# A change to a kernel

A Trainium2 kernel in raw Bass. Each change is traced through the code before it is run; then its result is given, and at the end why.

## The inputs

From the reference program:

~~~python
D_MODEL = 1024
BATCH = 1
SEQ = 256
DEPTH = 1
GLA_HEADS = 4
GLA_DK = 128
GLA_DV = 256
GLA_RANK = 16
GLA_TAU = 16.0
GLA_CHUNK = 64
GLA_QK = GLA_HEADS * GLA_DK
GLA_V = GLA_HEADS * GLA_DV
SGU_GROUPS = 8
SGU_CH = D_MODEL // SGU_GROUPS
SGU_W = SGU_GROUPS * SGU_CH
SGU_CHUNK = 128
PEER_HEADS = 8
PEER_NKEYS = 128
PEER_NEXP = PEER_NKEYS * PEER_NKEYS
PEER_DQ = 256
PEER_TOPK = 16
PEER_BLOCK = 128
EPS = 1e-6
IN_SIZES = (GLA_QK, GLA_QK, GLA_V, GLA_V, GLA_RANK, SGU_W, SGU_W, D_MODEL, D_MODEL)
IN_WIDTH = sum(IN_SIZES)
IN_SPLITS = [int(s) for s in np.cumsum(IN_SIZES)[:-1]]
DEPTH_2 = 2
GRID_W = 64
CTX_LEN = 256
ROPE_THETA = 10000.0
Q_BLOCK = 128
MLA_HEADS = 4
MLA_Q_RANK = 256
MLA_KV_RANK = 128
MLA_NOPE = 64
MLA_ROPE = 32
MLA_V = 64
DIFF_HEADS = 4
DIFF_QK = 32
DIFF_V = 2 * DIFF_QK
GQA_HEADS = 8
GQA_KV_HEADS = 2
GQA_DIM = 64
GQA_GROUP = GQA_HEADS // GQA_KV_HEADS
MIX_WIDTH = MLA_HEADS * MLA_V + DIFF_HEADS * DIFF_V + GQA_HEADS * GQA_DIM
def setup_inputs(seed=0):
    out = dict(first_inputs(seed))
    for name, value in second_inputs(seed + 1).items():
        if name != "x":
            out[name + "_2"] = value
    return out
def setup_inputs(seed=0):
    import zlib
    import numpy as np
    out = dict(_drawn_inputs(seed))
    spreads = {}
    factors = {'b_ada': 4.124,
     'norm1_w': 8.0,
     'w_alpha_up': 2.741,
     'b_alpha': 8.0,
     'gla_norm_w': 8.0,
     'sgu_ln_w': 8.0,
     'sgu_ln_b': 8.0,
     'sgu_b': 8.0,
     'norm2_w': 8.0,
     'peer_w_q': 8.0,
     'peer_keys1': 8.0,
     'peer_keys2': 8.0,
     'peer_down': 8.0,
     'peer_up': 8.0,
     'final_norm_w': 2.899,
     'g_attn_pre_2': 2.919,
     'g_mla_q_2': 8.0,
     'g_mla_kv_2': 6.572,
     'lambda_q2_2': 4.18,
     'lambda_k2_2': 7.059,
     'g_diff_sub_2': 24.616,
     'g_gqa_q_2': 8.0,
     'g_gqa_k_2': 8.0,
     'g_ffn_post_2': 2.893,
     'g_attn_post_2': 4.615,
     'lambda_q1_2': 8.0,
     'lambda_k1_2': 8.0}
    for name, (base, spread) in spreads.items():
        noise = np.random.default_rng([zlib.crc32(name.encode()), seed]).standard_normal(out[name].shape)
        drawn = base * np.exp(spread * noise) if base else spread * noise
        out[name] = __import__('jax').numpy.asarray(drawn.astype(out[name].dtype))
    for name, factor in factors.items():
        out[name] = (out[name] * factor).astype(out[name].dtype)
    return out
~~~

## The kernel

This version passes the check below. Parts that the changes do not touch are left out, as marked.

~~~python
from contextlib import ExitStack
import numpy as np
import concourse.bass as bass
from concourse import mybir
ALU = mybir.AluOpType
ACT = mybir.ActivationFunctionType
AX = mybir.AxisListType
F32 = mybir.dt.float32
F32R = mybir.dt.float32r
U32 = mybir.dt.uint32
P = 128
EPS = 1e-6
D = 1024
NEG = -3.0e38
LAM_INIT = [0.8 - 0.6 * float(np.exp(-0.3 * l)) for l in range(2)]
SCALES = [1.0 / float(np.sqrt(96.0)), 1.0 / float(np.sqrt(32.0)), 1.0 / 8.0]
# ... lines 17 to 20 left out
COLS = {}
# ... lines 22 to 29 left out
CONS = {}
_n = 0
for _name, _w in [("ident", 128), ("iota", 128), ("cosS", 32), ("sinS", 32), ("cosL", 64), ("sinL", 64), ("sel", 2)]:
    CONS[_name] = (_n, _w)
    _n += _w
NCON = _n
# ... lines 36 to 41 stand in the diff
    def __init__(self, sems):
        self.sem = sems
        self.ops = {e: [] for e in ENGINES + ("sp",)}
        self.count = {e: 0 for e in ENGINES}
        self.seen = {e: {} for e in self.ops}
        self.vals = {}
        self.thread = Thread("start")
        self.clock = 0.0
    def wait(self, eng, tokens):
        for t in tokens:
            if t is None:
                continue
            if isinstance(t, list):
# ... lines 55 to 57 left out
            if self.seen[eng].get(name, 0) < val:
                self.seen[eng][name] = val
                self.ops[eng].append(("w", sem, val))
    def put(self, eng, fn, waits, mark=True):
        self.wait(eng, self.thread.pend.pop(eng, []))
        self.wait(eng, waits)
        if not mark:
            self.ops[eng].append(("i", fn, None, 0))
            return None
        self.count[eng] += 1
        self.ops[eng].append(("i", fn, self.sem[eng], 1))
        t = (eng, self.sem[eng], self.count[eng])
        self.thread.last[eng] = t
        return t
    def latest(self, eng):
        return (eng, self.sem[eng], self.count[eng]) if self.count[eng] else None
    def dma(self, eng, out, in_, name, sem, waits):
        self.wait(eng, self.thread.pend.pop("dma", []))
        self.wait(eng, waits)
        self.vals[name] = self.vals.get(name, 0) + 16
        self.ops[eng].append(("i", lambda e: e.dma_start(out, in_), sem, 16))
        return (name, sem, self.vals[name])
    def barrier(self):
        now = list(self.thread.last.values())
        for e in ENGINES + ("dma",):
            self.thread.pend[e] = now + self.thread.pend.get(e, [])
def interleave(q, threads, flags, locks):
    outer = q.thread
    def step(t):
        q.thread = t
        try:
            said = next(t.steps)
        except StopIteration:
            t.over = True
            return
        t.need = None
        if isinstance(said, tuple):
            t.need = said
        else:
            t.ready = q.clock + said
    def blocked(t):
        if t.need is None:
            return False
        kind, key = t.need
# ... lines 102 to 112 stand in the diff
        now = [t for t in free if t.ready <= q.clock]
# ... lines 114 to 120 stand in the diff
    q.thread = outer
def program(nc, dram, out_d, xs_d, order):
    used = []
    with ExitStack() as st:
# ... lines 125 to 127 left out
        Q = Queues(sems)
        def mm(out, lhsT, rhs, start, stop, *w, mark=False, passes=4):
# ... lines 130 to 133 left out
            return Q.put("pe", lambda e: e.matmul(out, lhsT, rhs, start=start, stop=stop, skip_group_check=True),
# ... lines 135 to 138 left out
        def own(eng, link):
            return Q.latest(eng) if link else None
        def act(out, in_, func, *w, bias=0.0, scale=1.0, accum=None, link=True):
            w = [own("act", link), list(w)]
            if accum is None:
                return Q.put("act", lambda e: e.activation(out, in_, func, bias=bias, scale=scale), w)
            return Q.put("act", lambda e: e.activation(out, in_, func, bias=bias, scale=scale, accum_out=accum), w)
        def tt(out, a, b, op, *w, eng="dve", link=True):
            return Q.put(eng, lambda e: e.tensor_tensor(out, a, b, op), [own(eng, link), list(w)])
        def ts(out, a, s1, s2, op0, op1, *w, link=True):
            if op1 is None:
                return Q.put("dve", lambda e: e.tensor_scalar(out, a, s1, None, op0), [own("dve", link), list(w)])
            return Q.put("dve", lambda e: e.tensor_scalar(out, a, s1, s2, op0, op1), [own("dve", link), list(w)])
        def stt(out, a, s, b, op0, op1, *w, link=True):
            return Q.put("dve", lambda e: e.scalar_tensor_tensor(out=out, in0=a, scalar=s, in1=b, op0=op0, op1=op1),
                         [own("dve", link), list(w)])
# ... lines 155 to 158 left out
        def rsum(out, a, op, *w, link=True):
            return Q.put("dve", lambda e: e.tensor_reduce(out, a, AX.X, op), [own("dve", link), list(w)])
# ... lines 161 to 170 left out
        CS = sb("CS", 48, F32R)
        cols, cons = sb("cols", NCOL), sb("cons", NCON)
        MOD, AB, ST = sb("MOD", 240), sb("AB", 176), sb("ST", 320)
        TMP = sb("TMP", 2816)
# ... lines 175 to 181 left out
        def v2(ap, a):
            return ap.rearrange("p (a b) -> p a b", a=a)
        H1 = (v2(HH[:, :], 8), v2(HL[:, :], 8))
        col = {n: cols[:, o:o + w] for n, (o, w) in COLS.items()}
# ... lines 186 to 241 left out
        rots = {}
# ... lines 243 to 251 left out
        def use_banks(s):
            rots[Q.thread.name] = [s, 0]
        heaps = {}
        def alloc(words):
            h = heaps[Q.thread.name]
            a = h["n"]
            h["n"] += words
            assert h["n"] <= h["end"], (Q.thread.name, h["n"] - h["start"], h["end"] - h["start"])
            return h["in"][:, a:a + words]
# ... lines 261 to 269 left out
        def stats(n):
            b = 160 if Q.thread.name in ("B", "C") else 0
            a = stat["n"].get(b, 0)
            if a + n > 160:
                a = 0
            stat["n"][b] = a + n
            return ST[:, b + a:b + a + n]
        def rstd(ss, n, width, *w):
            a, y, r, out = stats(n), stats(n), stats(n), stats(n)
            t = ts(a, ss, 1.0 / width, EPS, ALU.mult, ALU.add, *w)
            t = act(y, a, ACT.Sqrt, t)
            recip(r, y, t)
            tt(y, r, r, ALU.mult)
            stt(y, y, -0.5, a, ALU.mult, ALU.mult)
            t = stt(out, y, 1.5, r, ALU.add, ALU.mult)
            return out, t
        def sumsq(src3, ss, junk, *w):
            for i in range(2):
                t = act(junk, src3[:, i, :], ACT.Square, *w, accum=ss[:, i:i + 1])
            return t
# ... lines 290 to 294 left out
        def norm_T(x3, A, B, xn, ht, H, *w, tx=None):
# ... lines 296 to 300 left out
            for i in range(2):
# ... lines 302 to 304 left out
                for k0 in (0, 4):
# ... lines 306 to 309 left out
                    for k in range(4):
# ... lines 311 to 314 left out
                        else:
                            u = act(ht3[:, k, c], b.ap[:, k * P:(k + 1) * P], ACT.Identity, t, scale=A[:, q],
                                    bias=B[:, q], link=False)
# ... lines 318 to 337 left out
        def tok(keys, H, b, n, *w):
            first = True
            for c, key in enumerate(keys):
                ch = Chunk(key)
                wp = (v2(ch.hi, 4), v2(ch.lo, 4))
                for i in range(2):
                    for k in range(4):
                        hs = [h[:, 4 * c + k, i * P:(i + 1) * P] for h in H]
                        for m, (x, y) in enumerate(pairs(hs, [q[:, k, :] for q in wp])):
                            last = i == 1 and k == 3 and m == 2
                            t = mm(b.ap[:, i * n:(i + 1) * n], x, y, first, c == 1 and k == 3 and m == 2, b.free,
                                   ch.t, *w, mark=last, passes=1)
                            first = False
# ... lines 351 to 372 left out
        flags = {}
        scope = ExitStack()
        EXT = sb("EXT", 4096, where=scope)
        X = EXT[:, 0:2048]
# ... lines 377 to 383 left out
        c1 = CS[:, 0:16].rearrange("p (k m) -> p k m", m=2)
        c2 = CS[:, 16:48].rearrange("p (k s m) -> p s k m", s=2, m=2)
        s3 = v2(sil[:, 8:24], 2)
        cp(c1[:, :, 0], sil[:, 0:8], t)
# ... lines 388 to 397 stand in the diff
                    for k in range(2):
                        x = cs[:, (2 * c + k) * m:(2 * c + k + 1) * m]
                        for n, y in enumerate((ch.hi, ch.lo)):
                            last = k == 1 and n == 1
                            t = mm(b.ap[0:m, :], x, y[:, k * 512:(k + 1) * 512], c == 0 and k == 0 and n == 0,
                                   c == 3 and last, b.free, ch.t, t_cs, mark=last, passes=1)
                    ch.done(t)
# ... lines 405 to 411 stand in the diff
                b = Bank()
                for n in range(4):
                    t = mm(b.ap[:, n * ns:(n + 1) * ns], row[0:m, n * P:(n + 1) * P], con["sel"][0:m, 0:ns], True,
                           True, b.free, u, t_cons, mark=(n == 3))
                rowb["free"][z] = t
                d = v2(dst, ns)[:, :, 4 * g:4 * g + 4]
                t = tt(d, b.ap[:, 0:4 * ns].rearrange("p (n s) -> p s n", s=ns),
                       bias[:, 4 * g:4 * g + 4].unsqueeze(1).to_broadcast([P, ns, 4]), ALU.add, t, link=False)
                b.done(t)
                flags[name + ("t",)] = t
        def affine_cols(n, w, scale, *wt):
# ... lines 423 to 446 stand in the diff
            nonlocal t_x
            use_banks([0, 1, 2, 3, 4, 5])
            heap(R, 0, 28640)
            big, ht = EXT[:, 2048:4096], alloc(2048)
            tx = norm(X3, big, ht, t_x)
            yield from ada(("ada",), CS[:, 0:16], 1, range(0, 4), col["b_ada"], MOD[:, 0:48])
            A1, t_A1 = affine_cols(0, col["norm1"], MOD[:, 8:16], flags[("ada", "t")])
            t_h = yield from norm_T(X3, A1, MOD[:, 0:8], big, ht, H1, t_cons, t_A1, tx=tx)
            HT3 = v2(ht, 8)
            qT, kT, vt = alloc(1024), alloc(1024), alloc(2048)
# ... lines 457 to 459 left out
            gws, lnw, lnb = alloc(1024), alloc(1024), alloc(1024)
            t_rows = [load("row", d, dram["rows"][o:o + 1024].partition_broadcast(P))
# ... lines 462 to 465 left out
            msk = alloc(256)
            t_msk = Q.put("pool", lambda e: e.memset(msk, 1.0), [])
            t_msk = Q.put("pool", lambda e: e.memset(msk.rearrange("p (a b) -> p a b", b=64)[:, :, 0:1], 0.0),
# ... lines 469 to 475 left out
            for j in range(4):
# ... lines 477 to 479 left out
                dst = (qT if j < 2 else kT)[:, (j % 2) * 512:(j % 2) * 512 + 512]
                t_qk = cp(dst, b.ap, t, eng="act", link=False)
                b.done(t_qk)
                yield 0.0
            z, la, Gc, eA = alloc(1024), alloc(1024), alloc(1024), alloc(1024)
            for j in range(2):
                b = Bank()
                for i in range(2):
                    h = 2 * j + i
                    t = mm(b.ap[:, i * 256:i * 256 + 256], wau[0:16, h * P:(h + 1) * P], alrT[0:16, :], True, True,
                           b.free, t_wau, t_alr, mark=(i == 1))
                for i in range(2):
                    h = 2 * j + i
# ... lines 493 to 515 stand in the diff
                    t = act(v2(dst, 2)[:, :, j * 256:(j + 1) * 256], v2(b.ap, 2), func, t, link=False)
                    b.done(t)
                    flags["ev"] = t
                return evac
# ... lines 520 to 537 stand in the diff
            for i in range(2):
                b = Bank()
                for h in range(4):
                    t = tr(b.ap[:, h * P:(h + 1) * P], kt[:, h * 256 + i * P:h * 256 + (i + 1) * P], ident, b.free,
                           t_ktail, mark=(h == 3))
                t = cp(ktT[:, i * 512:(i + 1) * 512], b.ap, t, eng="act", link=False)
                b.done(t)
                t_ktT.append(t)
            AT = alloc(1024)
            t_AT = []
            for i in range(2):
                b = Bank()
                for h in range(4):
                    s = slice(h * 256 + i * P, h * 256 + (i + 1) * P)
                    t = mm(b.ap[:, h * P:(h + 1) * P], ki[:, s], qd[:, s], True, True, b.free, t_qd, mark=(h == 3))
# ... lines 553 to 559 left out
            for c in range(3):
                rows = slice(64 * (c % 2), 64 * (c % 2) + 64)
                for j in range(2):
                    b = Bank()
                    for i in range(2):
                        h = 2 * j + i
                        t = mm(b.ap[:, i * 256:(i + 1) * 256], ktT4[rows, c // 2, h, :],
                               vt3[rows, c // 2, h * 256:(h + 1) * 256], True, True, b.free, t_ktT[c // 2], t_v,
                               mark=(i == 1))
                    for i in range(2):
                        h = 2 * j + i
                        d = S[c][:, h * 256:(h + 1) * 256]
                        if c == 0:
                            u = cp(d, b.ap[:, i * 256:(i + 1) * 256], t, link=False)
                        else:
                            u = stt(d, S[c - 1][:, h * 256:(h + 1) * 256], egl[:, 4 * h + c:4 * h + c + 1],
# ... lines 576 to 585 stand in the diff
                    b = Bank()
                    for m in range(2):
                        h = 2 * j + m
                        oc = slice(m * 256, (m + 1) * 256)
                        t = mm(b.ap[:, oc], AT[:, i * 512 + h * P:i * 512 + (h + 1) * P],
                               vt3[:, i, h * 256:(h + 1) * 256], True, False, b.free, t_AT[i], t_v)
                        for c in (2 * i, 2 * i + 1):
                            if c == 0:
                                continue
                            r = slice(64 * (c % 2), 64 * (c % 2) + 64)
                            t = mm(b.ap[r, oc], qd[:, h * 256 + c * 64:h * 256 + c * 64 + 64],
                                   S[c - 1][:, h * 256:(h + 1) * 256], False, c % 2 == 1, t_S[c],
                                   mark=(c % 2 == 1 and m == 1))
                    dst = o[:, i * 1024 + j * 512:i * 1024 + (j + 1) * 512]
                    t = cp(dst, b.ap, t, link=False)
                    b.done(t)
                    for m in range(2):
                        n = i * 4 + 2 * j + m
                        t_o = act(xn[:, m * 256:(m + 1) * 256], dst[:, m * 256:(m + 1) * 256], ACT.Square, t,
                                  accum=so[:, n:n + 1])
            ro, t_ro = rstd(so, 8, 256, t_o)
            for n in range(8):
                s = slice(n * 256, (n + 1) * 256)
# ... lines 609 to 628 stand in the diff
                    for m in range(4):
                        g = 4 * j + m
                        t = mm(b.ap[:, m * P:(m + 1) * P], sgw[:, g * P:(g + 1) * P], sv3[:, i, g * P:(g + 1) * P],
                               True, True, b.free, t_sgw, t_ln, mark=(m == 3))
                    for m in range(4):
                        g = 4 * j + m
                        d = v2(su, 2)[:, i, g * P:(g + 1) * P]
                        t_s = stt(d, b.ap[:, m * P:(m + 1) * P], col["sgu_b"][:, g:g + 1], d, ALU.add, ALU.mult, t,
                                  t_su, link=False)
                    b.done(t_s)
            def evac_gate(dst, func, *w):
                def evac(j, b, t):
                    tmp = xn[:, (j % 2) * 512:(j % 2) * 512 + 512]
# ... lines 642 to 695 left out
            for h in range(8):
# ... lines 697 to 704 left out
                for i in range(2):
                    for s in range(2):
                        t = mm(b.ap[:, (i * 2 + s) * P:(i * 2 + s + 1) * P],
                               q[:, s * 256 + i * P:s * 256 + (i + 1) * P], keys[:, s * P:(s + 1) * P], True, True,
                               b.free, t_q, t_keys, mark=(i == 1 and s == 1))
# ... lines 710 to 714 left out
                        SC2[:, n * P:(n + 1) * P]) for n in range(4)], t)
                yield 0.0
            IF = alloc(512)
            t_if = cp(IF, I16)
# ... lines 719 to 724 stand in the diff
                   V5[:, i, 1, :, :].unsqueeze(2).to_broadcast([P, 8, 16, 16]), ALU.add)
                tv, tp = alloc(128), alloc(128).bitcast(U32)
                for h4 in (0, 4):
                    top16([(cand[:, h * 256:(h + 1) * 256], tv[:, h * 16:(h + 1) * 16], tp[:, h * 16:(h + 1) * 16],
                            SC2[:, (h - h4) * 256:(h - h4 + 1) * 256]) for h in range(h4, h4 + 4)],
                          own("dve", True))
                    yield 8.0
                sel = []
                for s in range(2):
                    pu, pf, res, ohb = alloc(128).bitcast(U32), alloc(128), alloc(128), alloc(2048)
                    eng = ("dve", "pool")[s]
                    if s == 0:
                        ts(pu, tp, 4, None, ALU.logical_shift_right, None)
# ... lines 738 to 749 left out
                sm = stats(8)
                t = tt(gt3, tv3, tv3[:, :, 0:1].to_broadcast([P, 8, 16]), ALU.subtract)
                t = act(gt, gt, ACT.Exp, t)
                rsum(sm, gt3, ALU.add, t)
                recip(sm, sm)
                t = tt(gt3, gt3, sm.unsqueeze(2).to_broadcast([P, 8, 16]), ALU.mult)
                for res, oh, t in sel:
                    t = rsum(res, oh, ALU.add, t)
                yield 10.0
                b = Bank()
                for n, src in enumerate((gt, sel[0][0], sel[1][0])):
                    t2 = tr(b.ap[:, n * P:(n + 1) * P], src, ident, b.free, t, mark=(n == 2))
                u = cp(TMP[:, 2048:2816].rearrange("p (n t) -> p n t", n=3)[:, :, i * P:(i + 1) * P],
# ... lines 763 to 771 stand in the diff
            main.pend[e] = [ends]
        use_banks([4, 5, 6, 7])
        NE = 16
        G3 = [v2(EXT[:, :], NE), v2(R[:, :], P - NE)]
        oh_free = [None] * 2
        for t4 in range(64):
            b = Bank()
            z = t4 % 2
            o1 = TMP[:, z * 1024:z * 1024 + 512].rearrange("p (m e) -> p m e", m=4)
            o2 = TMP[:, z * 1024 + 512:z * 1024 + 1024].rearrange("p (m e) -> p m e", m=4)
            four = slice(4 * t4, 4 * t4 + 4)
            io = iota.unsqueeze(1).to_broadcast([P, 4, P])
            u = tt(o1, io, i1T[:, four].unsqueeze(2).to_broadcast([P, 4, P]), ALU.is_equal, oh_free[z], t_idx,
# ... lines 785 to 792 left out
            for d, e in ((G3[0], slice(0, NE)), (G3[1], slice(NE, P))):
                t_G = cp(d[:, :, four], g[:, e, :], t, eng="act", link=False)
# ... lines 795 to 804 left out
        def second_product(j, key, acc, x, t, n):
            ch = Chunk(key)
            for i in range(2):
                for h in range(2):
                    c = acc[2 * i + h]
                    xs = [q[:, i * P:(i + 1) * P] for q in x]
# ... lines 811 to 819 left out
        def peer():
            held = {}
            for j in range(P + LAG):
                if j < P:
                    b = Bank()
                    t = feat(("peer", j, (0, 1024)), H1, b.ap[:, 0:256], b)
                    a = TMP[:, (j % 3) * 256:(j % 3) * 256 + 256]
                    u = act(a, b.ap[:, 0:256], ACT.Gelu, t, afree[j % 3], oh_free, link=False)
# ... lines 828 to 844 stand in the diff
        X3, XC3 = v2(S3[:, 0:2048], 2), v2(S3[:, 2048:4096], 2)
        heap(S3, 4096, 4096 + 644)
        srow, lamc = alloc(640), alloc(4)
# ... lines 848 to 882 left out
        def qkv(l, s, x3, m, H, kv, q, DS, *w):
            keep = mark()
            HTv = alloc(2048)
            xn = alloc(2048)
# ... lines 887 to 902 left out
            def chunk(j, n=256):
                b = Bank()
                nme = "win2k" if j == 7 else "win2"
                key = (nme, l) if j == 7 else (nme, l, j)
                return b, tok([key + ((c * 4 * n, (c + 1) * 4 * n),) for c in range(2)], H, b, n, t_h)
            def low_rank(src3, kc, g, wb, t_wb, n, t, t_a):
# ... lines 909 to 912 left out
                r, _ = rstd(ssx, 2, width, t)
# ... lines 914 to 976 left out
            r, _ = rstd(ssg, 2 * nh, 64, t)
# ... lines 978 to 1017 left out
            d0 = 0 if q is not None else 256
# ... lines 1019 to 1031 left out
        def attend(l, q, kvs, H, DS, obanks, *w):
# ... lines 1033 to 1039 left out
            RS = alloc(48)
# ... lines 1041 to 1057 left out
            def score(n):
                i, kind, h, qa, ks, _, _ = units[n]
# ... lines 1060 to 1067 left out
                t = act(PR[n % 4][:, 0:W], b.ap[:, 0:W], ACT.Exp, t, pfree[n % 4], bias=mx[:, 1:2],
                        scale=SCALES[kind], accum=RS[:, c:c + 1], link=False)
# ... lines 1070 to 1081 left out
            def values(n):
                i, kind, h, _, _, vc, final = units[n]
                if h == 0:
                    obank[(i, kind)] = Bank(obanks[(3 * i + kind) % len(obanks)])
                b = obank[(i, kind)]
                for k in range(nk):
                    t = mm(b.ap[:, 64 * h:64 * h + 64], PT[n % 3][:, k * P:(k + 1) * P],
                           views[k // 2][3][:, k % 2, vc:vc + 64], k == 0, k == nk - 1, b.free, info[n],
                           mark=(k == nk - 1))
                ptfree[n % 3] = t
                if not final:
                    return
                c = [4, 8, 8][kind]
                r = RS[:, 24 * i + (0, 4, 12)[kind]:24 * i + (4, 12, 20)[kind]]
                recip(r, r, t, info[n])
                o3 = b.ap[:, 0:64 * c].rearrange("p (h d) -> p h d", h=c)
                rb = r.unsqueeze(2).to_broadcast([P, c, 64])
                y = Yt[:, i * 1024:(i + 1) * 1024]
                if kind != 1:
                    d = y[:, 0:256] if kind == 0 else y[:, 512:1024]
                    t = tt(d.rearrange("p (h d) -> p h d", h=c), o3, rb, ALU.mult, t)
                    b.done(t)
                    done[i].append(t)
                    return
                on, sqd = DS[:, 0:512], DS[:, 512:768]
                t = tt(on.rearrange("p (h d) -> p h d", h=8), o3, rb, ALU.mult, t)
                b.done(t)
                on4 = on.rearrange("p (h u d) -> p h u d", h=4, u=2)
                d3 = y[:, 256:512].rearrange("p (h d) -> p h d", h=4)
                stt(d3, on4[:, :, 1, :], lamc[:, l:l + 1], on4[:, :, 0, :], ALU.mult, ALU.add)
                s3 = sqd.rearrange("p (h d) -> p h d", h=4)
                tt(s3, d3, d3, ALU.mult)
                sd = stats(4)
                t = rsum(sd, s3, ALU.add)
                r2, _ = rstd(sd, 4, 64, t)
# ... lines 1117 to 1135 stand in the diff
            phase(keep)
            return ty + out
        def add_normed(x3, Y, junk, gB, *w):
            ssx = stats(2)
            t = sumsq(v2(Y, 2), ssx, junk, *w)
            r, _ = rstd(ssx, 2, D, t)
            for i in range(2):
                y = v2(Y, 2)[:, i, :]
                stt(y, y, r[:, i:i + 1], gB, ALU.mult, ALU.mult, *w)
                t = tt(x3[:, i, :], x3[:, i, :], y, ALU.add)
# ... lines 1146 to 1159 left out
        def ffn(l, x3, m, H, rest, *w):
            keep = mark()
            gB, Y, junk = alloc(1024), alloc(2048), alloc(2048)
            t_h = yield from norm_T(x3, m["FA"], m["FB"], Y, junk, H, *w)
            yield ("lock", "ffn")
            use_banks([4])
            if Q.thread.name == "L":
                flags["filler"] = "L"
            t_gB = spread(m["gf"], gB)
            acc = [Bank(i) for i in range(4)]
            held = {}
            hb_free = list(Q.latest(e) for e in ("act", "dve"))
            for j in range(NF + LAG):
                if j < NF:
# ... lines 1174 to 1184 stand in the diff
                yield 0.0
            t = []
            for i in range(2):
                for h in range(2):
# ... lines 1189 to 1191 left out
                    t.append(u)
            locks.pop("ffn")
            flags.pop("filler", None)
            use_banks(rest)
# ... lines 1196 to 1200 left out
        def latent():
            use_banks([4, 5])
            yield ("lock", "ffn")
            flags["filler"] = "L"
            yield from peer()
            flags.pop("filler")
            yield ("flag", "second")
            t_x, t_fn, t_gB = flags["second"]
            for i in range(2):
                for h in range(2):
                    c = acc[2 * i + h]
                    s = slice(h * 512, (h + 1) * 512)
                    y = yb[:, s]
                    t = tt(y, c.ap, gB[:, s], ALU.mult, flags["y"], t_gB)
                    c.done(t)
                    t = tt(X3[:, i, s], X3[:, i, s], y, ALU.add, t_x)
            locks.pop("ffn")
            ss = stats(2)
            t = sumsq(X3, ss, yb, t)
            r, _ = rstd(ss, 2, D, t)
            for i in range(2):
                t_x = stt(X3[:, i, :], X3[:, i, :], r[:, i:i + 1], fn, ALU.mult, ALU.mult, t_fn)
            heap(S3, L0, L1)
            phase()
            yield ("flag", "lam")
            kvl, q = alloc(KV), alloc(2560)
            for l in range(2):
                yield from qkv(l, 0, X3, lat[l], H1, kvl, q, DSL, t_x, flags["lam"])
                yield ("flag", ("kv", l))
                use_banks([4, 5, 6] if l == 0 else [0, 1, 2, 3, 4, 5, 6])
                t_y = yield from attend(l, q, [kvl, flags[("kv", l)][0]], H1, DSL, [7], flags[("kv", l)][1])
                flags[("free", l)] = True
                use_banks([5, 6])
                t_x = yield from out_proj(l, X3, lat[l], H1, t_y)
                yield 8.0
                t_x = yield from ffn(l, X3, lat[l], H1, [5, 6], t_x)
                yield 8.0
            flags["out"] = t_x
        def context():
            use_banks([6, 7])
            heap(S3, C0, L0)
            yield ("flag", "late")
            yield ("flag", "room")
            for e in ENGINES + ("dma",):
                Q.thread.pend[e] = [flags["late"], flags["room"]]
            t_x = load("x3", S3[:, 0:2048], xs_d[:, :])
            Q.thread.pend["dma"] = [flags["room"]]
            t_xc = load("xc", XC3, dram["ctx"].rearrange("b (i p) d -> p (b i) d", p=P))
            t_srow = load("srow", srow, dram["rows"][4096:4736].partition_broadcast(P))
            t_fn = load("fn", fn, dram["rows"][3072:4096].partition_broadcast(P))
            t_gB = spread(MOD[:, 40:48], gB)
            flags["second"] = (t_x, t_fn, t_gB)
            low = mark()
            q = alloc(2560)
            yield 3.0
            for l in range(2):
                r = srow[:, 320 * l + 192:320 * l + 320].rearrange("p (a b c) -> p a b c", a=2, b=2)
                pr, e, e2 = alloc(64), stats(2), stats(2)
                t = tt(v2(pr, 2), r[:, :, 0, :], r[:, :, 1, :], ALU.mult, t_srow)
                t = rsum(e, v2(pr, 2), ALU.add)
                t = act(e2, e, ACT.Exp, t)
                lm = lamc[:, l:l + 1]
                tt(lm, e2[:, 1:2], e2[:, 0:1], ALU.subtract, t)
                ts(lm, lm, LAM_INIT[l], None, ALU.subtract, None)
                g = srow[:, 320 * l:320 * l + 64]
                t = ts(g, g, 1.0 - LAM_INIT[l], None, ALU.mult, None)
            flags["lam"] = t
            yield from qkv(0, 1, XC3, cxt[0], HC, kvc, q, DSC, t_xc)
            flags[("kv", 0)] = (kvc, list(Q.thread.last.values()))
            yield ("lock", "ffn")
            use_banks([0, 1, 2])
            t_y = yield from attend(0, q, [kvc], HC, DSC, [3])
            phase(low)
            t_xc = yield from out_proj(0, XC3, cxt[0], HC, t_y)
            yield 8.0
            t_xc = yield from ffn(0, XC3, cxt[0], HC, [5, 6], t_xc)
            yield ("flag", ("free", 0))
# ... lines 1278 to 1287 stand in the diff
        Q.wait("sp", [t, flags["xs"]])
        if order is None:
            return used
        block = st.enter_context(nc.Block())
        def run(eng, name):
            for op in Q.ops[name]:
                if op[0] == "w":
                    eng.wait_ge(op[1], op[2])
                else:
                    ins = op[1](eng)
                    if op[2] is not None:
                        ins.then_inc(op[2], op[3])
        @block.sync
        def _(eng):
            run(eng, "sp")
        @block.gpsimd
        def _(eng):
            run(eng, "pool")
        @block.scalar
        def _(eng):
            run(eng, "act")
        @block.vector
        def _(eng):
            run(eng, "dve")
        @block.tensor
        def _(eng):
            run(eng, "pe")
    return used
def constants():
# ... lines 1317 to 1320 left out
    row, colm = (tok_ // 64).astype(np.float32), (tok_ % 64).astype(np.float32)
# ... lines 1322 to 1328 left out
    o, _ = CONS["sel"]
# ... lines 1330 to 1332 left out
def kernel(**inputs):
# ... lines 1334 to 1348 left out
    rows = np.concatenate(
# ... lines 1350 to 1365 left out
        "ada": tiles(a["w_ada"][0], 512),
        "ada2": np.stack([tiles(a["w_ada_2"][l], 512) for l in range(2)]),
# ... lines 1368 to 1387 left out
    def make(order):
        nc = bacc.Bacc("TRN2", target_bir_lowering=False, num_devices=1)
        dram = {n: nc.dram_tensor("in_" + n, v.shape, mybir.dt.from_np(v.dtype), kind="ExternalInput").ap()
                for n, v in arrays.items()}
        xs = nc.dram_tensor("xs", (P, 2048), F32, kind="Internal").ap()
        out = nc.dram_tensor("out_0", (1, 256, D), F32, kind="ExternalOutput").ap()
        return nc, program(nc, dram, out, xs, order)
    _, order = make(None)
    nc, _ = make(order)
    r = launch(nc, [{"in_" + n: v for n, v in arrays.items()}], core_ids=[0])
    return r.results[0]["out_0"]
~~~

## The check

Each version is built for the chip and then run in the instruction-level simulator with its race detector on. The run must end, and the outputs must be finite and agree with the reference within bounds. A version can fail by a data race, a semaphore race, a deadlock, NaN or inf, wrong values, a read of memory that it has not written, or a refusal by the build. The simulator fills memory that was never written with NaN and refuses most reads of bytes that still belong to an earlier tile.

## Change 1, to the kernel above

~~~diff
--- before.py
+++ after.py
@@ -36,6 +36,7 @@
 class Thread:
     def __init__(self, name, steps=None):
         self.name, self.steps, self.ready, self.over = name, steps, 0.0, False
+        self.need, self.rank = None, 0
         self.last = {}
         self.pend = {}
 class Queues:
@@ -102,11 +103,9 @@
         if kind == "flag":
             return key not in flags
         return locks.get(key, t.name) != t.name
-    for t in threads:
-        t.need = None
     while True:
         alive = [t for t in threads if not t.over]
-        if not alive:
+        if not alive or threads[-1].over:
             break
         free = [t for t in alive if not blocked(t)]
         assert free
@@ -114,7 +113,7 @@
         if not now:
             q.clock = min(t.ready for t in free)
             continue
-        t = min(now, key=lambda t: flags.get("filler") == t.name)
+        t = min(now, key=lambda t: (flags.get("filler") == t.name, t.rank))
         if t.need is not None and t.need[0] == "lock":
             locks[t.need[1]] = t.name
         step(t)
@@ -388,10 +387,14 @@
         tt(c1[:, :, 1], sil[:, 0:8], c1[:, :, 0].bitcast(F32), ALU.subtract)
         cp(c2[:, :, :, 0], s3)
         t_cs = tt(c2[:, :, :, 1], s3, c2[:, :, :, 0].bitcast(F32), ALU.subtract)
-        rowb = {"n": 0, "free": [None, None]}
-        def ada(name, cs, ns, groups, bias, dst, rows=TMP, pace=0.0):
+        rowb = {"n": 0, "free": [None, None], "at": 0}
+        def ada(name, cs, ns, groups, bias, dst, pace=0.0):
             m = 2 * ns
             for g in groups:
+                flags["idle"] = list(Q.thread.last.values())
+                if Q.thread.name == "B":
+                    yield ("flag", "run")
+                flags.pop("idle")
                 b = Bank()
                 for c in range(4):
                     ch = Chunk(name + (g, (c * 1024, (c + 1) * 1024)))
@@ -405,7 +408,7 @@
                     yield pace
                 z = rowb["n"] % 2
                 rowb["n"] += 1
-                row = rows[:, z * 512:(z + 1) * 512]
+                row = TMP[:, rowb["at"] + z * 512:rowb["at"] + (z + 1) * 512]
                 u = cp(row[0:m, :], b.ap[0:m, :], t, rowb["free"][z], eng="act", link=False)
                 b.done(u)
                 yield 1.0
@@ -423,24 +426,24 @@
             o = AB[:, n * 16:n * 16 + 8]
             return o, stt(o, scale, 1.0, w, ALU.add, ALU.mult, *wt)
         lat, cxt = [], []
-        def modulate2(l, rows, pace):
-            mod = MOD[:, 48 + 96 * l:144 + 96 * l]
-            yield from ada(("ada2", l), CS[:, 16:48], 2, range(12), col["b_ada2" + "ab"[l]], mod, rows, pace)
-            for s, lst in ((0, lat), (1, cxt)):
-                m = mod[:, 48 * s:48 * s + 48]
-                n = 2 + 4 * l + 2 * s
-                a, _ = affine_cols(n, col[f"apre{l}"], m[:, 8:16], flags[("ada2", l, "t")])
-                f, _ = affine_cols(n + 1, col[f"fpre{l}"], m[:, 32:40])
-                ga, gf = AB[:, n * 16 + 8:n * 16 + 16], AB[:, n * 16 + 24:n * 16 + 32]
-                tt(ga, m[:, 16:24], col[f"apost{l}"], ALU.mult)
-                tt(gf, m[:, 40:48], col[f"fpost{l}"], ALU.mult)
-                lst.append(dict(A=a, B=m[:, 0:8], FA=f, FB=m[:, 24:32], ga=ga, gf=gf))
         def modulations():
             use_banks([6, 7])
-            yield 8.0
+            yield 25.0
             yield from ada(("ada",), CS[:, 0:16], 1, range(4, 12), col["b_ada"], MOD[:, 0:48], pace=3.0)
             flags["A2"] = affine_cols(1, col["norm2"], MOD[:, 32:40], flags[("ada", "t")])
-            yield from modulate2(0, TMP, 3.0)
+            for l in range(2):
+                mod = MOD[:, 48 + 96 * l:144 + 96 * l]
+                yield from ada(("ada2", l), CS[:, 16:48], 2, range(12), col["b_ada2" + "ab"[l]], mod, pace=3.0)
+                for s, lst in ((0, lat), (1, cxt)):
+                    m = mod[:, 48 * s:48 * s + 48]
+                    n = 2 + 4 * l + 2 * s
+                    a, _ = affine_cols(n, col[f"apre{l}"], m[:, 8:16], flags[("ada2", l, "t")])
+                    f, _ = affine_cols(n + 1, col[f"fpre{l}"], m[:, 32:40])
+                    ga, gf = AB[:, n * 16 + 8:n * 16 + 16], AB[:, n * 16 + 24:n * 16 + 32]
+                    tt(ga, m[:, 16:24], col[f"apost{l}"], ALU.mult)
+                    tt(gf, m[:, 40:48], col[f"fpost{l}"], ALU.mult)
+                    lst.append(dict(A=a, B=m[:, 0:8], FA=f, FB=m[:, 24:32], ga=ga, gf=gf))
+            flags["late"] = list(Q.thread.last.values())
         gateT, i1T, i2T = TMP[:, 2048:2304], TMP[:, 2304:2560], TMP[:, 2560:2816]
         t_idx = []
         def mixer():
@@ -493,23 +496,13 @@
                     t_z = ts(z[:, h * 256:(h + 1) * 256], b.ap[:, i * 256:i * 256 + 256],
                              col["b_alpha"][:, h:h + 1], None, ALU.add, None, t, link=False)
                 b.done(t_z)
-            t = stt(eA, z, -1.0, z, ALU.mult, ALU.min, t_z)
-            t = act(eA, eA, ACT.Exp, t)
-            t = ts(eA, eA, 1.0, None, ALU.add, None, t)
-            t = act(eA, eA, ACT.Ln, t)
-            stt(la, z, 0.0, eA, ALU.min, ALU.subtract, t)
-            def scan(out, d0, d1, *w):
-                return Q.put("dve", lambda e: e.tensor_tensor_scan(out, d0, d1, 0.0, ALU.mult, ALU.add),
-                             [own("dve", True), list(w)])
-            for h in range(4):
-                s = slice(h * 256, (h + 1) * 256)
-                t_G = scan(Gc[:, s], msk, la[:, s], t_msk)
-            yield 0.0
-            def project(c0, evac):
+            def project(c0, evac, side=None):
                 for j in range(4):
                     b = Bank()
                     t = tok([("win", c0 + j, (c * 1024, (c + 1) * 1024)) for c in range(2)], H1, b, 256)
                     evac(j, b, t)
+                    if side is not None:
+                        next(side, None)
                     yield 0.0
             def evac_to(dst, func):
                 def evac(j, b, t):
@@ -520,18 +513,42 @@
             vt3 = v2(vt, 2)
             G16 = Gc.rearrange("p (c t) -> p c t", t=64)
             egl = alloc(16)
-            t_egl = act(egl, G16[:, :, 63], ACT.Exp, t_G, scale=1.0 / 16)
-            t_kt = tt(la.rearrange("p (c t) -> p c t", t=64), G16[:, :, 63:64].to_broadcast([P, 16, 64]), G16,
-                      ALU.subtract)
-            t_e1 = act(z, Gc, ACT.Exp, scale=1.0 / 16)
-            t_e2 = act(eA, Gc, ACT.Exp, scale=-1.0 / 16)
-            t_e3 = act(la, la, ACT.Exp, t_kt, scale=1.0 / 16)
             qd, ki, kt = z, eA, la
-            t_ktail = tt(kt, kT, la, ALU.mult, t_e3, t_qk)
-            tt(ki, kT, ki, ALU.mult, t_e2)
-            t_qd = stt(qd, qT, 128 ** -0.5, qd, ALU.mult, ALU.mult, t_e1, t_qk)
-            yield from project(0, evac_to(vt, ACT.Copy))
+            dt = {}
+            def scan(out, d0, d1, *w):
+                return Q.put("dve", lambda e: e.tensor_tensor_scan(out, d0, d1, 0.0, ALU.mult, ALU.add),
+                             [own("dve", True), list(w)])
+            def decays():
+                t = stt(eA, z, -1.0, z, ALU.mult, ALU.min, t_z)
+                t = act(eA, eA, ACT.Exp, t)
+                yield
+                t = ts(eA, eA, 1.0, None, ALU.add, None, t)
+                t = act(eA, eA, ACT.Ln, t)
+                yield
+                stt(la, z, 0.0, eA, ALU.min, ALU.subtract, t)
+                for h in range(4):
+                    s = slice(h * 256, (h + 1) * 256)
+                    t_G = scan(Gc[:, s], msk, la[:, s], t_msk)
+                yield
+                dt["egl"] = act(egl, G16[:, :, 63], ACT.Exp, t_G, scale=1.0 / 16)
+                e2 = act(eA, Gc, ACT.Exp, t_G, scale=-1.0 / 16)
+                t = tt(la.rearrange("p (c t) -> p c t", t=64), G16[:, :, 63:64].to_broadcast([P, 16, 64]), G16,
+                       ALU.subtract)
+                yield
+                e3 = act(la, la, ACT.Exp, t, scale=1.0 / 16)
+                e1 = act(z, Gc, ACT.Exp, t, scale=1.0 / 16)
+                tt(ki, kT, ki, ALU.mult, e2)
+                yield
+                dt["kt"] = tt(kt, kT, la, ALU.mult, e3, t_qk)
+                dt["qd"] = stt(qd, qT, 128 ** -0.5, qd, ALU.mult, ALU.mult, e1, t_qk)
+                yield
+            side = decays()
+            yield from project(0, evac_to(vt, ACT.Copy), side)
             t_v = flags["ev"]
+            sv, su = alloc(2048), alloc(2048)
+            yield from project(12, evac_to(sv, ACT.Gelu), side)
+            t_sv = flags["ev"]
+            t_egl, t_ktail, t_qd = dt["egl"], dt["kt"], dt["qd"]
             ktT = alloc(1024)
             ktT4 = ktT.rearrange("p (i h k) -> p i h k", i=2, h=4)
             t_ktT = []
@@ -576,10 +593,27 @@
                                     b.ap[:, i * 256:(i + 1) * 256], ALU.mult, ALU.add, t, t_egl, t_S[c], link=False)
                     b.done(u)
                 t_S[c + 1] = u
-            sv, su = alloc(2048), alloc(2048)
-            yield from project(12, evac_to(sv, ACT.Gelu))
-            t_sv = flags["ev"]
-            o, xn = alloc(2048), big
+            def layer_norm():
+                mu, sq = stats(2), stats(2)
+                rsum(mu, sv3, ALU.add, t_sv)
+                ts(mu, mu, -1.0 / D, None, ALU.mult, None)
+                for i in range(2):
+                    t = ts(sv3[:, i, :], sv3[:, i, :], mu[:, i:i + 1], None, ALU.add, None)
+                t = sumsq(sv3, sq, xn3[:, 0, :], t)
+                yield
+                rl, _ = rstd(sq, 2, D, t)
+                stt(sv3[:, 0, :], sv3[:, 0, :], rl[:, 0:1], lnw, ALU.mult, ALU.mult, t_rows)
+                yield
+                stt(sv3[:, 1, :], sv3[:, 1, :], rl[:, 1:2], lnw, ALU.mult, ALU.mult, t_rows)
+                tt(sv3[:, 0, :], sv3[:, 0, :], lnb, ALU.add)
+                yield
+                dt["ln"] = tt(sv3[:, 1, :], sv3[:, 1, :], lnb, ALU.add)
+                yield
+            xn = big
+            sv3, xn3 = v2(sv, 2), v2(xn, 2)
+            yield from project(8, evac_to(su, ACT.Gelu), layer_norm())
+            t_su, t_ln = flags["ev"], dt["ln"]
+            o = alloc(2048)
             so = stats(8)
             for i in range(2):
                 for j in range(2):
@@ -609,20 +643,6 @@
                 hs = slice((n % 4) * 256, (n % 4) * 256 + 256)
                 t_on = stt(o[:, s], o[:, s], ro[:, n:n + 1], gws[:, hs], ALU.mult, ALU.mult, t_rows, t_ro,
                            link=False)
-            sv3, xn3 = v2(sv, 2), v2(xn, 2)
-            mu, sq = stats(2), stats(2)
-            rsum(mu, sv3, ALU.add, t_sv)
-            ts(mu, mu, -1.0 / D, None, ALU.mult, None)
-            for i in range(2):
-                t = ts(sv3[:, i, :], sv3[:, i, :], mu[:, i:i + 1], None, ALU.add, None)
-            t = sumsq(sv3, sq, xn3[:, 0, :], t)
-            rl, _ = rstd(sq, 2, D, t)
-            for i in range(2):
-                stt(sv3[:, i, :], sv3[:, i, :], rl[:, i:i + 1], lnw, ALU.mult, ALU.mult, t_rows)
-                t_ln = tt(sv3[:, i, :], sv3[:, i, :], lnb, ALU.add)
-            yield 0.0
-            yield from project(8, evac_to(su, ACT.Gelu))
-            t_su = flags["ev"]
             for i in range(2):
                 for j in range(2):
                     b = Bank()
@@ -719,6 +739,8 @@
             I5f = IF.rearrange("p (i s h k) -> p i s h k", i=2, s=2, h=8)
             yield 12.0
             for i in range(2):
+                if i == 1:
+                    flags.pop("run")
                 cand = alloc(2048)
                 c4 = cand.rearrange("p (h a b) -> p h a b", h=8, a=16)
                 tt(c4, V5[:, i, 0, :, :].unsqueeze(3).to_broadcast([P, 8, 16, 16]),
@@ -763,9 +785,12 @@
                        v2(b.ap[:, 0:384], 3), t2, eng="act", link=False)
                 b.done(u)
                 t_idx.append(u)
-        threads = [Thread("B", modulations()), Thread("A", mixer())]
-        interleave(Q, threads, flags, {})
-        ends = [list(t.last.values()) for t in threads] + [flags["xs"]]
+            yield ("flag", "idle")
+        fill = Thread("B", modulations())
+        first = Thread("A", mixer())
+        flags["run"] = True
+        interleave(Q, [fill, first], flags, {})
+        ends = [list(t.last.values()) for t in (fill, first)] + [flags["xs"]]
         main = Thread("M")
         Q.thread = main
         for e in ENGINES + ("dma",):
@@ -828,17 +853,13 @@
                     b.done(u)
                     v = tt(a, a, (G3[0][:, j, :] if j < NE else G3[1][:, j - NE, :]), ALU.mult, u, t_G, link=False)
                     held[j] = split_hidden(j, a, v)
+                    yield 0.0
                 if j >= LAG:
                     x, t = held.pop(j - LAG)
                     flags["y"] = second_product(j - LAG, ("peer", j - LAG, (1024, 2048)), acc, x, t, P)
                 if j == 100:
                     flags["room"] = [v]
                 yield 0.0
-        def modulations_late():
-            use_banks([7])
-            yield 10.0
-            yield from modulate2(1, TMP[:, 1024:2048], 8.0)
-            flags["late"] = list(Q.thread.last.values())
         scope.close()
         S3 = R
         HC = (v2(sb("HCH", 2048, F32R)[:, :], 8), v2(sb("HCL", 2048, F32R)[:, :], 8))
@@ -1117,19 +1138,17 @@
                 tt(d3, d3, r2.unsqueeze(2).to_broadcast([P, 4, 64]), ALU.mult)
                 done[i].append(tt(d3, d3, srow[:, 320 * l:320 * l + 64].unsqueeze(1).to_broadcast([P, 4, 64]),
                                   ALU.mult))
-            A, B = (2, 3) if l else (1, 2)
+            A, B = 2, 3
             for n in range(N + B):
                 if n < N:
                     score(n)
-                yield 0.0 if l else 0.4
                 if A <= n < N + A:
                     turn(n - A)
-                yield 0.0 if l else 0.4
                 if n >= B:
                     values(n - B)
                 if n == N // 2 + B + 1:
                     ty = turn_split(Yt[:, 0:1024], H, 0, done[0], *w)
-                yield 0.0 if l else 0.6
+                yield 0.0 if l else 1.0
             yield 3.0
             out = turn_split(Yt[:, 1024:2048], H, 1, done[1])
             yield 2.0
@@ -1174,11 +1193,14 @@
                     b = Bank()
                     for n in range(2):
                         t = feat(("ffn", l, 2 * j + n, (0, 1024)), H, b.ap[:, n * 256:(n + 1) * 256], b, t_h)
+                        if n == 0:
+                            yield 0.0
                     a = junk[:, (j % 3) * 256:(j % 3) * 256 + 256]
                     u = act(a, b.ap[:, 0:256], ACT.Silu, t, afree[j % 3], hb_free, link=False)
                     u = tt(a, a, b.ap[:, 256:512], ALU.mult, u, link=False)
                     b.done(u)
                     held[j] = split_hidden(j, a, u)
+                    yield 0.0
                 if j >= LAG:
                     x, t = held.pop(j - LAG)
                     t_y = second_product(j - LAG, ("ffd", l, j - LAG, (0, 1024)), acc, x, t, NF)
@@ -1278,10 +1300,15 @@
             kv1 = alloc(KV)
             yield from qkv(1, 1, XC3, cxt[1], HC, kv1, None, DSC, t_xc)
             flags[("kv", 1)] = (kv1, list(Q.thread.last.values()))
-        threads = [Thread("F", modulations_late()), Thread("L", latent()), Thread("C", context())]
-        for t in threads:
+        L, C = Thread("L", latent()), Thread("C", context())
+        C.rank = 1
+        for t in (L, C, fill):
             for e in ENGINES:
                 t.pend[e] = [list(main.last.values())]
+        rots["B"] = [[7], 0]
+        rowb["at"] = 1024
+        flags["run"] = True
+        threads = [fill, C, L]
         interleave(Q, threads, flags, locks)
         Q.thread = main
         t = load("out", out_d.rearrange("b (i p) d -> p (b i) d", p=P), X3, flags["out"], eng="sp")
~~~

### Trace

1. The diff in order.
- `Thread` gains `need` and `rank`. `interleave` no longer resets `need`, stops once `threads[-1].over`, and breaks ties by rank.
- `ada` gains an idle/run handshake and takes its rows from `TMP` at `rowb["at"]`.
- `modulate2` is folded into `modulations`, which starts after 25.0.
- The decay code becomes the generator `decays`, stepped inside `project(0)` and `project(12)`.
- `sv` and `su` are allocated earlier. Layer norm becomes a generator stepped in `project(8)`.
- `run` is popped at i == 1, and the mixer ends by asking for `idle`.
- `fill` is suspended and resumed on bank 7 with rows at 1024.
- `peer` and `ffn` gain yields, one of them between the two halves of an `ffn` bank. `attend` uses A, B = 2, 3.

2. Handshake, first phase. B sets `idle`, yields `("flag", "run")`, then pops. Could A's own `ada` pop B's `idle` in between? While `run` is present B is unblocked, its `ready` is old, and it is first in the list with rank 0, so `min` picks it again at once. `run` goes only at i == 1, long after A's `ada`. No double pop arises.

3. Stop point. After `flags.pop("run")`, B finishes its current group, sets `idle` and blocks before `b = Bank()`, so it holds no bank and no row. A resumes at `idle`, ends, and the loop breaks. What if B had already ended? `idle` would be absent and `assert free` would fire. B has 8 + 12 + 12 = 32 groups of at least 4*3.0 + 1.0 = 13.0, so it ends no earlier than 25 + 416 = 441. The mixer's clock cannot be totalled from the printed lines. B's first 20 groups alone need 285, so an unfinished B is likely.

4. Resume. `fill.need` stays `("flag", "run")` and `flags["run"] = True` is set again. B pops the `idle` left there. The one-hots of the G loop use `TMP` 0:2048. `fill.pend` for every engine holds main's last tokens, so the row write at 1024 waits. `peer` writes `a` at columns 0:768, disjoint from 1024:2048. Bank 7 is not in L's `[4, 5]`, and C waits for `late`, set at B's end. `lat` and `cxt` are used only after `late`. This closes.

5. Ending early. The second list is `[fill, C, L]`. L's layer-1 attend needs `("kv", 1)`, which C sets after its last operation, and B ended before `late`. Nothing is dropped.

6. `decays`, with eight `next` calls for six segments. Calls 1 to 4 fall in `project(0)`: exp, ln, scans, then `egl`, `e2` and the subtraction. Call 5 gives `e3`, `e1` and `ki`. Call 6 sets `dt["kt"]` and `dt["qd"]`. The read of `dt` follows call 8.

7. Does `tt(ki, kT, ki, ALU.mult, e2)` lack `t_qk`? `e2` is a later count on the same ACT semaphore as the copy that produced `t_qk`, so waiting for `e2` covers kT. `e2` overwrites eA and waits `t_G`, after the DVE read of eA. `e1` overwrites z and waits a still later DVE token. `e3` waits the subtraction. All are ordered.

8. `layer_norm` has four segments and `project(8)` makes four trips, so `dt["ln"]` is set on the last. The junk write to `big` waits a DVE token behind `t_sv`, whose PE producers follow the transposes that read `big`. `sv3` and `xn3` are assigned before the generator runs. The later Squares into `xn` are linked on ACT. `sv`, `su` and `o` move, but their sum is the same.

9. `attend` with A, B = 2, 3 at l = 0. At n = 3, `score` writes PR[3], `turn(1)` writes PT[1], and `values(0)` reads PT[0]. At n = 20, `turn(18)` uses PT[0] and `values(17)` PT[2]. At the last trip n = N+2, only `values(N-1)` runs. `pfree` and `ptfree` guard reuse. `turn_split` at N//2+B+1 follows `values(N//2+1)`, so `done[0]` is filled.

10. The yield in `ffn` while bank 4 is held. C's layer-0 ffn uses `[4]`, and L's layer-0 attend uses `[4, 5, 6]`. Can L take bank 4 between C's halves? If they overlap, L's score would write bank 4 with the same old `free`, and C's second half would meet L's ACT read. So the question is timing.

11. C starts attend when L pops the lock. L still has its qkv, but wins ties by rank and must itself pause for C to advance. Both attends then pause 1.0 per trip and roughly alternate. With 4+8+8 heads times two halves, N = 40, so 43 trips each. After its loop C still pauses 3.0, 2.0 and 8.0, and runs out_proj and norm_T, before it takes bank 4. L needs only to reach `use_banks([5, 6])` in that time. The pauses inside qkv and the clock cost of a matmul are in left-out lines, so C's lead cannot be computed. A lead of a few trips is absorbed by the 13.0 of pauses; a long lead is not.

12. L's own ffn holds bank 4 while C has `[5, 6]`, so that side closes. In `peer` the new yield follows `b.done(u)`, so no rotating bank is held; accumulators 0 to 3 are under the `ffn` lock.

13. Lock cycle: C takes `ffn` before attend and pops it in its ffn. L asks for it later and C needs nothing from L until `("free", 0)`, already set after L's attend. No cycle.

14. Weighing. The moved arithmetic closes on printed lines, and so does the handshake if B is unfinished when the mixer asks for `idle`. The riskiest access is the held bank 4 across the yield. C's pauses after attend, and L's switch to `[5, 6]`, probably keep the two apart. If they do not, the first failure would be an unordered PE/ACT access to that bank. The forecast is a pass, with that reservation.

Verdict before the run: it passes the check (chance of passing: 64 in 100).

### Result

The version failed with a data race.

~~~text
PsumBankConflict: PSUM bank conflict (core 0): DVE READ(bk4) and the earlier PE WRITE(bk4) both use PSUM bank 4, partitions 0-31, and nothing orders them: the earlier instruction is PE instruction #9347 and engine DVE is only synchronized with PE instructions through #9332.
Prior Instruction I-22764 :  PE Matmult out=[dt.float32@bk4_set+256:[[512, 128], [1, 256]]] in=[dt.float32r@HCH_set+512:[[2048, 128], [1, 256]], dt.float32r@SPL_set+4352:[[6144, 128], [1, 128]]] start_tensor_calc=False stop_tensor_calc=False tile_size=(128, 128) tile_position=(0, 0) 
Current Instruction I-10539 : DVE TensorReduce wait:S[s_pe]>=928 out=[dt.float32@ST_set+150:[[320, 128], [1, 1]]] in=[dt.float32@bk4_set:[[512, 128], [1, 512]]] op=AluOpType.max axis=AxisListType.X  update:S[s_dve]++1
~~~

## Trying a fix

Step 10 found this fault. PE #9347 writes `bk4_set+256` from `HCH`: the second half of C's `ffn` bank. The DVE max over 512 columns is L's `score`, waiting `s_pe` 928, through #9332. C must therefore not yield while holding bank 4; L's own `ffn` may.

~~~diff
--- before.py
+++ after.py
@@ -1194,5 +1194,5 @@
                     for n in range(2):
                         t = feat(("ffn", l, 2 * j + n, (0, 1024)), H, b.ap[:, n * 256:(n + 1) * 256], b, t_h)
-                        if n == 0:
+                        if n == 0 and Q.thread.name == "L":
                             yield 0.0
                     a = junk[:, (j % 3) * 256:(j % 3) * 256 + 256]
~~~

C now takes bank 4, fills both halves and calls `b.done(u)` without a yield, so L's next `Bank()` sees the new `free`. L keeps its middle yield: C has then moved to `[5, 6]` or ended, since `use_banks(rest)` follows the lock's release directly. No space or count changes, but the interleaving shifts. A bank held across a yield in the left-out lines of `qkv` or `out_proj` could still be hidden. A pass is the likelier outcome. Chance of passing: 82 in 100.

The patched version passed the check.

The pass bears out that C's yield inside the bank was the fault. The patch cures it and gives up only C's switch point between the two halves; L keeps its own. "C must therefore not yield while holding bank 4" is too strong: the yield is safe where no other live thread's rotation contains that bank. The reservation about `qkv` and `out_proj` rests on left-out lines. The patched version was not run on a chip.

## Why change 1 failed

The deciding rule is the checker's, stated in the message: two engines on one PSUM bank and the same partitions need an order between them. The Trainium skill's PSUM page says that such a meeting raises an error and that colliding reads mostly return wrong data, so a chip is exposed to harm. Likely L's scores also overwrite C's first half before `ACT.Silu` reads it (not run).

In the version before the change both rotations already shared bank 4. The protection was that `ffn` did not yield between `Bank()` and `b.done(u)`, so the next taker always received a `free` that covered the last reads.

The trace in hindsight. Step 10 found the pair, and step 11 asked whether they overlap. Step 14 then assumed "C's pauses after attend, and L's switch to `[5, 6]`, probably keep the two apart".

Nothing printed enforces that. C may start attend at L's first pause after `locks.pop("ffn")`, while L is still in its `qkv`. Both attends pause 1.0 per trip, so those pauses do not shrink C's lead. Only 3.0 + 2.0 + 8.0 = 13.0 of explicit pauses, plus out_proj and norm_T, stand before C takes bank 4.

No flag or lock makes C's ffn wait for L's attend: `("free", 0)` is requested after that ffn. `rank` lets a ready L run inside the new gap, which makes the meeting easier. Steps 10 and 14 named only L's ACT read; the access reported first is the DVE max read, so step 14's forecast of a PE/ACT failure was wrong in its engine. The patched version needs no estimate of timing, because C no longer has a gap there.

To carry over. When a yield is added to a cooperatively scheduled emitter, check whether a PSUM bank is held between its `Bank()` and `done`, and whether another live thread's rotation contains that bank. Estimated pauses are not an ordering; look for the lock, flag or disjoint bank list.
